# SSD decay matrices: work moved from the vector engine to ScalarE and GpSimd, with the causal mask relocated

A Trainium2 kernel in Tile, reviewed for correctness before it was run.

## The reference

~~~python
import math
import jax, jax.numpy as jnp
from jax import lax
import numpy as np
D_MODEL = 2048
BATCH = 1
SEQ = 256
DEPTH = 1
CHUNK = 64
PLE_DIM = 256
NORM_EPS = 1e-6
SSD_HEADS = 16
SSD_HEAD_DIM = 64
SSD_WIDTH = SSD_HEADS * SSD_HEAD_DIM
SSD_GROUPS = 2
SSD_STATE = 128
SSD_CONV = 4
SSD_CONV_CH = SSD_WIDTH + 2 * SSD_GROUPS * SSD_STATE
GLA_HEADS = 4
GLA_DK = 128
GLA_DV = 256
GLA_WIDTH = GLA_HEADS * GLA_DV
GLA_GATE_RANK = 16
GLA_GATE_NORMALIZER = 16.0
MIX_WIDTH = SSD_WIDTH + GLA_WIDTH
D_FF = 5632
FFN_CONV = 3
IN_SIZES = (SSD_WIDTH, SSD_WIDTH, SSD_GROUPS * SSD_STATE, SSD_GROUPS * SSD_STATE, SSD_HEADS,
            GLA_HEADS * GLA_DK, GLA_HEADS * GLA_DK, GLA_WIDTH, GLA_WIDTH, GLA_GATE_RANK)
IN_COLS = sum(IN_SIZES)
kernel_name = "hymba_ssd_gla_convffn_ple"
def _split_points(sizes):
    pts, acc = [], 0
    for s in sizes[:-1]:
        acc += s
        pts.append(acc)
    return pts
def _rmsnorm(x, g):
    xf = x.astype(jnp.float32)
    y = xf * lax.rsqrt(jnp.mean(xf * xf, axis=-1, keepdims=True) + NORM_EPS)
    return (y * g.astype(jnp.float32)).astype(x.dtype)
def _causal_dwconv(u, w, b):
    k, s = w.shape[0], u.shape[1]
    up = jnp.pad(u, ((0, 0), (k - 1, 0), (0, 0)))
    out = b
    for j in range(k):
        out = out + up[:, j:j + s] * w[j]
    return out
def _chunk_scan(decay, inc):
    def step(h, xs):
        d, u = xs
        return d * h + u, h
    h0 = jnp.zeros_like(inc[:, 0])
    _, h_prev = lax.scan(step, h0, (jnp.moveaxis(decay, 1, 0), jnp.moveaxis(inc, 1, 0)))
    return jnp.moveaxis(h_prev, 0, 1)
def _ssd_mixer(xs, z, bm, cm, dt_raw, conv_w, conv_b, dt_bias, a_log, d_skip, norm_g):
    f32 = jnp.float32
    b, s, _ = xs.shape
    nc = s // CHUNK
    r = SSD_HEADS // SSD_GROUPS
    xbc = jax.nn.silu(_causal_dwconv(jnp.concatenate([xs, bm, cm], axis=-1), conv_w, conv_b))
    xs, bm, cm = jnp.split(xbc, [SSD_WIDTH, SSD_WIDTH + SSD_GROUPS * SSD_STATE], axis=-1)
    x = xs.astype(f32).reshape(b, nc, CHUNK, SSD_GROUPS, r, SSD_HEAD_DIM)
    bc = bm.astype(f32).reshape(b, nc, CHUNK, SSD_GROUPS, SSD_STATE)
    cc = cm.astype(f32).reshape(b, nc, CHUNK, SSD_GROUPS, SSD_STATE)
    dt = jax.nn.softplus(dt_raw.astype(f32) + dt_bias.astype(f32)).reshape(b, nc, CHUNK, SSD_GROUPS, r)
    a = dt * (-jnp.exp(a_log.astype(f32))).reshape(SSD_GROUPS, r)
    a_cs = jnp.cumsum(a, axis=2)
    xdt = x * dt[..., None]
    a_t = jnp.moveaxis(a_cs, 2, -1)
    mask = jnp.tril(jnp.ones((CHUNK, CHUNK), dtype=bool))
    decay = jnp.exp(jnp.where(mask, a_t[..., :, None] - a_t[..., None, :], -jnp.inf))
    cb = jnp.einsum('bclgn,bcsgn->bcgls', cc, bc)
    y_diag = jnp.einsum('bcgls,bcgrls,bcsgrp->bclgrp', cb, decay, xdt)
    states = jnp.einsum('bcsgn,bcsgr,bcsgrp->bcgrpn', bc, jnp.exp(a_cs[:, :, -1:] - a_cs), xdt)
    h_prev = _chunk_scan(jnp.exp(a_cs[:, :, -1])[..., None, None], states)
    y_off = jnp.einsum('bclgn,bcgrpn,bclgr->bclgrp', cc, h_prev, jnp.exp(a_cs))
    y = y_diag + y_off + x * d_skip.astype(f32).reshape(SSD_GROUPS, r, 1)
    y = y.reshape(b, s, SSD_WIDTH) * jax.nn.silu(z.astype(f32))
    y = _rmsnorm(y.reshape(b, s, SSD_GROUPS, SSD_WIDTH // SSD_GROUPS),
                 norm_g.reshape(SSD_GROUPS, SSD_WIDTH // SSD_GROUPS)).reshape(b, s, SSD_WIDTH)
    return y.astype(z.dtype)
def _gla_mixer(q, k, v, g_out, gk_low, gk_up, gk_bias, norm_g):
    f32 = jnp.float32
    b, s, _ = q.shape
    nc = s // CHUNK
    q = q.astype(f32).reshape(b, nc, CHUNK, GLA_HEADS, GLA_DK) * (GLA_DK ** -0.5)
    k = k.astype(f32).reshape(b, nc, CHUNK, GLA_HEADS, GLA_DK)
    v = v.astype(f32).reshape(b, nc, CHUNK, GLA_HEADS, GLA_DV)
    gk = jax.nn.log_sigmoid((gk_low @ gk_up + gk_bias).astype(f32)) / GLA_GATE_NORMALIZER
    bcum = jnp.cumsum(gk.reshape(b, nc, CHUNK, GLA_HEADS, GLA_DK), axis=2)
    q_e = q * jnp.exp(bcum)
    k_e = k * jnp.exp(-bcum)
    mask = jnp.tril(jnp.ones((CHUNK, CHUNK), dtype=bool))
    attn = jnp.where(mask, jnp.einsum('bclhd,bcshd->bchls', q_e, k_e), 0.0)
    o = jnp.einsum('bchls,bcshv->bclhv', attn, v)
    kv = jnp.einsum('bcshd,bcshv->bchdv', k * jnp.exp(bcum[:, :, -1:] - bcum), v)
    s_prev = _chunk_scan(jnp.exp(bcum[:, :, -1])[..., None], kv)
    o = o + jnp.einsum('bclhd,bchdv->bclhv', q_e, s_prev)
    o = _rmsnorm(o, norm_g)
    o = o.reshape(b, s, GLA_WIDTH) * jax.nn.silu(g_out.astype(f32))
    return o.astype(g_out.dtype)
def _normal(k, shape, scale):
    return jax.random.normal(k, shape, jnp.float32) * scale
def setup_inputs(seed: int = 0) -> dict:
    key = jax.random.key(seed)
    ks = jax.random.split(key, 24)
    dt = jnp.exp(jax.random.uniform(ks[6], (DEPTH, SSD_HEADS), jnp.float32)
                 * (math.log(0.1) - math.log(0.001)) + math.log(0.001))
    return {
        "x": _normal(ks[0], (BATCH, SEQ, D_MODEL), 1.0),
        "p": _normal(ks[1], (DEPTH, BATCH, SEQ, PLE_DIM), 1.0),
        "norm_mix": 1.0 + _normal(ks[2], (DEPTH, D_MODEL), 0.02),
        "w_in": _normal(ks[3], (DEPTH, D_MODEL, IN_COLS), D_MODEL ** -0.5),
        "ssd_conv_w": _normal(ks[4], (DEPTH, SSD_CONV, SSD_CONV_CH), SSD_CONV ** -0.5),
        "ssd_conv_b": _normal(ks[5], (DEPTH, SSD_CONV_CH), 0.02),
        "ssd_dt_bias": dt + jnp.log(-jnp.expm1(-dt)),
        "ssd_a_log": jnp.log(jax.random.uniform(ks[7], (DEPTH, SSD_HEADS), jnp.float32, 1.0, 16.0)),
        "ssd_d": 1.0 + _normal(ks[8], (DEPTH, SSD_HEADS), 0.02),
        "ssd_norm": 1.0 + _normal(ks[9], (DEPTH, SSD_WIDTH), 0.02),
        "gla_gk_up": _normal(ks[10], (DEPTH, GLA_GATE_RANK, GLA_HEADS * GLA_DK), GLA_GATE_RANK ** -0.5),
        "gla_gk_bias": _normal(ks[11], (DEPTH, GLA_HEADS * GLA_DK), 0.02),
        "gla_norm": 1.0 + _normal(ks[12], (DEPTH, GLA_DV), 0.02),
        "w_out": _normal(ks[13], (DEPTH, MIX_WIDTH, D_MODEL), MIX_WIDTH ** -0.5),
        "norm_ffn": 1.0 + _normal(ks[14], (DEPTH, D_MODEL), 0.02),
        "ffn_w_up": _normal(ks[15], (DEPTH, D_MODEL, 2 * D_FF), D_MODEL ** -0.5),
        "ffn_conv_w": _normal(ks[16], (DEPTH, FFN_CONV, 2 * D_FF), FFN_CONV ** -0.5),
        "ffn_conv_b": _normal(ks[17], (DEPTH, 2 * D_FF), 0.02),
        "ffn_w_down": _normal(ks[18], (DEPTH, D_FF, D_MODEL), D_FF ** -0.5),
        "norm_ple": 1.0 + _normal(ks[19], (DEPTH, D_MODEL), 0.02),
        "ple_w_gate": _normal(ks[20], (DEPTH, D_MODEL, D_MODEL), D_MODEL ** -0.5),
        "ple_w_proj": _normal(ks[21], (DEPTH, PLE_DIM, D_MODEL), PLE_DIM ** -0.5),
        "norm_final": 1.0 + _normal(ks[22], (D_MODEL,), 0.02),
    }
def reference(x, p, norm_mix, w_in, ssd_conv_w, ssd_conv_b, ssd_dt_bias, ssd_a_log, ssd_d,
              ssd_norm, gla_gk_up, gla_gk_bias, gla_norm, w_out, norm_ffn, ffn_w_up,
              ffn_conv_w, ffn_conv_b, ffn_w_down, norm_ple, ple_w_gate, ple_w_proj, norm_final):
    split_pts = _split_points(IN_SIZES)
    for i in range(DEPTH):
        h = _rmsnorm(x, norm_mix[i])
        proj = h @ w_in[i]
        (s_x, s_z, s_b, s_c, s_dt, g_q, g_k, g_v, g_g, g_gk) = jnp.split(proj, split_pts, axis=-1)
        y_ssd = _ssd_mixer(s_x, s_z, s_b, s_c, s_dt, ssd_conv_w[i], ssd_conv_b[i],
                           ssd_dt_bias[i], ssd_a_log[i], ssd_d[i], ssd_norm[i])
        y_gla = _gla_mixer(g_q, g_k, g_v, g_g, g_gk, gla_gk_up[i], gla_gk_bias[i], gla_norm[i])
        mix = jnp.concatenate([y_ssd, y_gla], axis=-1) @ w_out[i]
        x = x + mix.astype(x.dtype)
        h = _rmsnorm(x, norm_ffn[i])
        u = _causal_dwconv(h @ ffn_w_up[i], ffn_conv_w[i], ffn_conv_b[i])
        gate, val = jnp.split(u, [D_FF], axis=-1)
        x = x + ((jax.nn.silu(gate) * val) @ ffn_w_down[i]).astype(x.dtype)
        pg = jax.nn.sigmoid(_rmsnorm(x, norm_ple[i]) @ ple_w_gate[i])
        x = x + (pg * (p[i] @ ple_w_proj[i])).astype(x.dtype)
    return _rmsnorm(x, norm_final)
_first_inputs = setup_inputs
def setup_inputs(seed=0):
    import zlib
    import numpy as np
    out = dict(_first_inputs(seed))
    spreads = {}
    factors = {'ssd_conv_b': 3.436,
     'ssd_d': 8.0,
     'ssd_norm': 4.993,
     'gla_gk_bias': 8.0,
     'gla_norm': 8.0,
     'norm_ffn': 4.788,
     'ffn_conv_b': 5.035,
     'norm_ple': 8.0,
     'norm_final': 2.833}
    for name, (base, spread) in spreads.items():
        noise = np.random.default_rng([zlib.crc32(name.encode()), seed]).standard_normal(out[name].shape)
        drawn = base * np.exp(spread * noise) if base else spread * noise
        out[name] = __import__('jax').numpy.asarray(drawn.astype(out[name].dtype))
    for name, factor in factors.items():
        out[name] = (out[name] * factor).astype(out[name].dtype)
    return out
_narrow_inputs = setup_inputs
def setup_inputs(seed=0):
    out = dict(_narrow_inputs(seed))
    wider = {'ssd_d': 3.95, 'ssd_norm': 3.19, 'gla_norm': 3.6, 'norm_ple': 12.0, 'norm_final': 3.17}
    for name, times in wider.items():
        mean = out[name].mean()
        out[name] = (mean + times * (out[name] - mean)).astype(out[name].dtype)
    return out
_drawn_inputs = setup_inputs
def setup_inputs(seed=0):
    import zlib
    import numpy as np
    out = dict(_drawn_inputs(seed))
    spreads = {}
    factors = {}
    for name, (base, spread) in spreads.items():
        noise = np.random.default_rng([zlib.crc32(name.encode()), seed]).standard_normal(out[name].shape)
        drawn = base * np.exp(spread * noise) if base else spread * noise
        out[name] = __import__('jax').numpy.asarray(drawn.astype(out[name].dtype))
    for name, factor in factors.items():
        out[name] = (out[name] * factor).astype(out[name].dtype)
    return out
~~~

## The kernel before

This version passed the check below.

Parts that the change does not touch are left out, as marked.

~~~python
from contextlib import ExitStack
import numpy as np
import concourse.bass as bass
import concourse.tile as tile
from concourse import mybir
from concourse._compat import with_exitstack
F32 = mybir.dt.float32
F32R = mybir.dt.float32r
I32 = mybir.dt.int32
AF = mybir.ActivationFunctionType
ALU = mybir.AluOpType
PSUM = bass.MemoryType.PSUM
T = 256
KT = 16
EPS = 1e-6
RSQRT_SEED = 1597463007.0
CH = 2048
HC = 1024
CW = 512
EXTRA = 24
WIDE = 6
VB = 352
VCH = 4 * VB
PRIO = 250
UPH = 22
N_PROJ = 2
N_V = 12
N_A = 36
N_OUT = 16
N_UP = 44
N_DN = 22
N_GATE = 16
OFF_PROJ = 0
OFF_V = OFF_PROJ + N_PROJ
OFF_A = OFF_V + N_V
OFF_OUT = OFF_A + N_A
OFF_F0 = OFF_OUT + N_OUT
OFF_F1 = OFF_F0 + N_UP + N_DN
OFF_GATE = OFF_F1 + N_UP + N_DN
N_CHUNK = OFF_GATE + N_GATE
TICK = 4
PLAN = [("v", i) for i in range(4)]
# ... lines 43 to 48 left out
COLS = {"conv": 0, "z": 1024, "q": 2576, "k": 3088, "g": 4624}
# ... lines 50 to 53 left out
ORDER = _order()
P_GMIX, P_GFFN, P_GPLE, P_GFIN = 0, 16, 32, 48
P_CW = 64
P_CB = P_CW + 48
P_DTB = P_CB + 12
P_ALOG = P_DTB + 16
P_D = P_ALOG + 16
P_SN = P_D + 8
P_GN = P_SN + 8
P_FW = P_GN + 2
P_FB = P_FW + 264
NPRM = P_FB + 88
C_ID, C_ONE, C_TRI, C_T64, C_U = 0, 128, 256, 384, 512
NCST = 640
# ... lines 68 to 73 left out
SEQ_UP = steps(2 * UPH, KT, 4)
SEQ_DN = steps(16, UPH, 5)
@with_exitstack
def trunk(ctx, tc, wst, wv, xin, pin, prm_d, cst_d, gku_d, out):
    nc = tc.nc
    V, S, G, PE = nc.vector, nc.scalar, nc.gpsimd, nc.tensor
    const = ctx.enter_context(tc.tile_pool(name="const", bufs=1))
    rpool = ctx.enter_context(tc.tile_pool(name="rpool", bufs=4))
    wpool = ctx.enter_context(tc.tile_pool(name="wpool", bufs=5))
    apool = ctx.enter_context(tc.tile_pool(name="apool", bufs=KT))
    gpool = ctx.enter_context(tc.tile_pool(name="gpool", bufs=24))
    small = ctx.enter_context(tc.tile_pool(name="small", bufs=1))
    dram = ctx.enter_context(tc.tile_pool(name="dram", bufs=1, space=bass.MemoryType.DRAM))
    pm = ctx.enter_context(tc.tile_pool(name="pm", bufs=4, space=PSUM))
    px = ctx.enter_context(tc.tile_pool(name="px", bufs=4, space=PSUM))
    ctx.enter_context(tc.manual_schedule(engines={mybir.EngineType.PE}))
    def slot(dtype=F32, shape=(128, 512)):
        return gpool.tile(list(shape), dtype, name="slot")
    def tmp():
        return small.tile([128, T], F32, name="tmp", bufs=10)
    def pmt():
        return pm.tile([128, 512], F32, name="pm_t")
    def pxt():
        return px.tile([128, 512], F32, name="px_t")
    def v3(ap, n):
        return ap.rearrange("p (a b) -> p a b", a=n)
    now = [0]
    tasks = []
    done = {}
    def tick():
        now[0] += 1
        for t in list(tasks):
            if t[0] <= now[0]:
                d = next(t[1], None)
                if d == 0:
                    continue
                if d is None:
                    tasks.remove(t)
                else:
# ... lines 113 to 125 left out
    def raw_tile():
        return rpool.tile([128, CH], F32, name="raw")
# ... lines 128 to 137 left out
    def prepare(raw, ci, n):
        half = width(ci) // 2
        parts = []
        for h in range(2):
            hi = wpool.tile([128, HC], F32R, name="whi")
            lo = wpool.tile([128, HC], F32R, name="wlo")
            for o in range(0, half, half // n):
# ... lines 145 to 147 left out
                V.tensor_tensor(out=lo[:, sl], in0=raw[:, rs], in1=hi[:, sl].bitcast(F32),
                                op=ALU.subtract)
            parts.append((hi, lo))
        return parts
# ... lines 152 to 181 left out
    def combine(ps):
# ... lines 183 to 185 left out
        return t
    def project(base, seq, acts, n_k, evac, single=None):
        ps = {}
        wt = None
        for n, (m, k) in enumerate(seq):
            if n % 16 == 0:
                wt = chunk(base + n // 16)
            if k == 0:
                ps[m] = pmt()
# ... lines 195 to 204 left out
    def split_scaled(src, gcol):
        a = apool.tile([128, 2, T], F32R, name="xg")
        S.activation(out=a[:, 0, :], in_=src, func=AF.Copy, scale=gcol)
        V.scalar_tensor_tensor(out=a[:, 1, :], in0=src, scalar=gcol,
                               in1=a[:, 0, :].bitcast(F32), op0=ALU.mult, op1=ALU.subtract)
        return a
    def split(src):
        a = slot(F32R, (128, 2, T))
        S.copy(out=a[:, 0, :], in_=src)
        V.tensor_tensor(out=a[:, 1, :], in0=src, in1=a[:, 0, :].bitcast(F32), op=ALU.subtract)
        return a
    class SumSq:
        def __init__(self):
            self.acc = small.tile([128, T], F32, name="acc", bufs=3)
            self.n = 0
        def add(self, src):
            if self.n == 0:
                S.activation(out=self.acc, in_=src, func=AF.Square)
            else:
                t = tmp()
                S.activation(out=t, in_=src, func=AF.Square)
                V.tensor_tensor(out=self.acc, in0=self.acc, in1=t, op=ALU.add)
            self.n += 1
        def token(self, width):
# ... lines 229 to 232 left out
            v = small.tile([128, 2], F32, name="rv", bufs=2)
            V.tensor_scalar(out=v, in0=ps[:, 0:2], scalar1=1.0 / width, scalar2=EPS,
                            op0=ALU.mult, op1=ALU.add)
            r = small.tile([128, 2], F32, name="rr", bufs=4)
            t = small.tile([128, 2], F32, name="rt", bufs=2)
# ... lines 238 to 241 left out
                                       op1=ALU.mult)
                V.tensor_tensor(out=t, in0=t, in1=v, op=ALU.mult)
                V.scalar_tensor_tensor(out=r, in0=t, scalar=1.5, in1=r, op0=ALU.add, op1=ALU.mult)
            return r
        def spread(self, r):
            rh = small.tile([128, 2], F32R, name="rh2", bufs=2)
            V.tensor_copy(out=rh, in_=r)
            rl = small.tile([128, 2], F32R, name="rl2", bufs=2)
            V.tensor_tensor(out=rl, in0=r, in1=rh.bitcast(F32), op=ALU.subtract)
            ds = []
            for p in (rh, rl):
                d = small.tile([128, T], F32R, name="diag", bufs=4)
                for c in range(2):
                    S.mul(out=d[:, c * 128:(c + 1) * 128], in_=ident,
                          mul=p[:, c:c + 1].bitcast(F32))
                ds.append(d)
            return ds
        def rows(self, ds):
            ps = pxt()
            for i, d in enumerate(ds):
                PE.matmul(ps[:, 0:T], lhsT=ones_r, rhs=d, start=i == 0, stop=i == 1)
            return ps[:, 0:T]
    def norm_task(sq, width, then, lag=6):
        with tc.high_priority(offset=2 * PRIO):
            r = sq.token(width)
            d = sq.spread(r)
        yield lag
        ps = sq.rows(d)
        keep = small.tile([128, T], F32, name="rb", bufs=2)
        S.copy(out=keep, in_=ps)
        then(r, keep)
    prm = const.tile([128, NPRM], F32, name="prm")
    x = const.tile([128, KT, T], F32, name="x")
    cst = const.tile([128, NCST], F32, name="cst")
    ident = cst[:, C_ID:C_ID + 128]
    ones = cst[:, C_ONE:C_ONE + 128]
    tri = cst[:, C_TRI:C_TRI + 128]
    t64 = cst[:, C_T64:C_T64 + 128]
    usuf = cst[:, C_U:C_U + 128]
    warm = slot(mybir.dt.bfloat16)
    V.memset(warm, 0.0)
    wps = pxt()
    for _ in range(9):
        PE.matmul(wps, lhsT=warm[:, 0:128], rhs=warm, start=True, stop=True)
    p_sb = slot()
    dma(p_sb, pin)
    raws = [raw_tile() for _ in range(2)]
    for a, b in ((0, 256), (256, 512), (512, 1024), (1024, 1536), (1536, 2048)):
        fetch(raws[0], 0, a, b)
    fetch(raws[1], 1, 0, HC)
    fetch(raws[1], 1, HC, CH)
    dma(prm[:, 0:P_CW], prm_d[:, 0:P_CW])
    for i in range(4):
        dma(x[:, 4 * i:4 * i + 4, :], xin[:, 4 * i:4 * i + 4, :])
        raws.append(raw_tile())
        fetch(raws[-1], OFF_V + i, 0, VCH // 2)
        fetch(raws[-1], OFF_V + i, VCH // 2, VCH)
    dma(cst, cst_d)
    p_s = [split(p_sb[:, k * T:(k + 1) * T]) for k in range(2)]
    ready[0] = prepare(raws[0], 0, 4)
    ready[1] = prepare(raws[1], 1, 2)
    pp = dram.tile([128, KT * T], F32, name="pp")
    proj = []
    stores = []
    for m in range(KT):
        wt = ready[m // 8]
        if m % 2 == 0:
            ps = pmt() if m % 4 == 0 else pxt()
        for k in range(2):
            mm3(ps[:, (m % 2) * T:(m % 2 + 1) * T], wt, (m % 8) * 2 + k, p_s[k], k == 0, k == 1)
        if m % 2 == 1:
            proj.append((m, ps))
    xa = []
    for i in range(4):
        xa += [split_scaled(x[:, k, :], pcol(P_GMIX + k)) for k in range(4 * i, 4 * i + 4)]
        ready[N_PROJ + i] = prepare(raws[2 + i], OFF_V + i, 2)
        if i < 2:
            with tc.high_priority(offset=PRIO):
                fetch_ahead(N_PROJ + 4 + i)
    def store_proj(m, ps):
        t = slot()
        if m % 4 == 1:
            S.copy(out=t, in_=ps)
        else:
            V.tensor_copy(out=t, in_=ps)
        stores.append((pp[:, (m - 1) * T:(m + 1) * T], t))
    for a in proj:
        store_proj(*a)
    ones_r = const.tile([128, 128], F32R, name="ones_r")
    cbh = const.tile([128, 12], F32, name="cbh")
    nega = const.tile([128, 32], F32, name="nega")
    gates_in = []
    def late_loads():
        dma(prm[:, P_CW:], prm_d[:, P_CW:])
        gku = slot()
        dma(gku[0:96, :], gku_d)
        gates_in.append(gku)
    sq_mix = SumSq()
    state = {}
    pend = []
    def late_work():
        for k in range(KT):
            sq_mix.add(x[:, k, :])
        S.copy(out=ones_r, in_=ones)
        S.mul(out=cbh, in_=prm[:, P_CB:P_CB + 12], mul=0.5)
        al = small.tile([128, 32], F32, name="al")
        V.tensor_copy(out=v3(al, 2),
                      in_=prm[:, P_ALOG:P_ALOG + 16].unsqueeze(1).broadcast_to([128, 2, 16]))
        S.activation(out=nega, in_=al, func=AF.Exp)
    def flush():
        if "rb" in state:
            for f in pend:
                f()
            pend.clear()
    def in_norm(r, keep):
        rt = const.tile([128, 2], F32, name="rtk")
        V.tensor_copy(out=rt, in_=r)
        rh = const.tile([128, T], F32, name="rh")
        S.mul(out=rh, in_=keep, mul=0.5)
        state["rb"], state["rt"], state["rh"] = keep, rt, rh
        mark("rt", 2)
        flush()
    def half_silu(c, out):
        t = tmp()
        S.activation(out=t, in_=c, func=AF.Tanh)
        V.scalar_tensor_tensor(out=out, in0=t, scalar=1.0, in1=c, op0=ALU.add, op1=ALU.mult)
    gk_in = const.tile([128, 2, 3, 32], F32, name="gk_in")
    G.memset(gk_in, 0.0)
    G.memset(gk_in[:, :, :, 16], 1.0)
    dta = const.tile([128, 32], F32, name="dta")
    a_tm = const.tile([128, 32], F32, name="a_tm")
    cs = const.tile([128, 32], F32, name="cs")
    csd = dram.tile([2, 16 * 128], F32, name="csd")
    esuf = const.tile([128, 32], F32, name="esuf")
    dtg = const.tile([128, 64], F32, name="dtg")
    gk_fm = [None, None]
    gv = [const.tile([128, 1024], F32, name=f"gv{c}") for c in range(2)]
    def ev_v(b, ps):
        for c in range(2):
            rt = state["rt"][:, c:c + 1]
            if b == 0:
                S.mul(out=dtg[:, c * 32:(c + 1) * 32], in_=ps[c][:, 0:32], mul=rt)
                S.mul(out=gv[c][:, 0:VB - 32], in_=ps[c][:, 32:VB], mul=rt)
            else:
                S.mul(out=gv[c][:, b * VB - 32:(b + 1) * VB - 32], in_=ps[c][:, 0:VB], mul=rt)
        mark(("v", b))
    def gates():
        yield from wait(("v", 0))
        V.tensor_copy(out=gk_in[:, :, :, 0:16],
                      in_=v3(dtg, 2)[:, :, 0:16].unsqueeze(2).broadcast_to([128, 2, 3, 16]))
        gku = gates_in.pop()[0:96, :]
        gku_r = slot(F32R)[0:96, :]
        S.copy(out=gku_r, in_=gku)
        V.tensor_tensor(out=gku_r[32:64, :], in0=gku[32:64, :], in1=gku_r[32:64, :].bitcast(F32),
                        op=ALU.subtract)
        def st(name):
            return small.tile([128, 32], F32, name=name)
        xr = st("dx")
        V.tensor_tensor(out=v3(xr, 2), in0=v3(dtg, 2)[:, :, 16:32],
                        in1=prm[:, P_DTB:P_DTB + 16].unsqueeze(1).broadcast_to([128, 2, 16]),
                        op=ALU.add)
        ab = st("dab")
        S.activation(out=ab, in_=xr, func=AF.Abs)
        e = st("de")
        S.activation(out=e, in_=ab, func=AF.Exp, scale=-1.0)
        d = st("dd")
        V.tensor_scalar(out=d, in0=e, scalar1=2.0, scalar2=None, op0=ALU.add)
        V.reciprocal(out=d, in_=d)
        s = st("ds")
        V.tensor_tensor(out=s, in0=e, in1=d, op=ALU.mult)
        q = st("dq")
        V.tensor_tensor(out=q, in0=s, in1=s, op=ALU.mult)
        r = st("dr")
        V.tensor_scalar(out=r, in0=q, scalar1=1.0 / 19.0, scalar2=None, op0=ALU.mult)
        for n in (17, 15, 13, 11, 9, 7, 5, 3):
            V.scalar_tensor_tensor(out=r, in0=r, scalar=1.0 / n, in1=q, op0=ALU.add, op1=ALU.mult)
        V.scalar_tensor_tensor(out=r, in0=r, scalar=1.0, in1=s, op0=ALU.add, op1=ALU.mult)
        V.tensor_scalar(out=r, in0=r, scalar1=2.0, scalar2=None, op0=ALU.mult)
        V.scalar_tensor_tensor(out=dta, in0=xr, scalar=0.0, in1=r, op0=ALU.max, op1=ALU.add)
        V.scalar_tensor_tensor(out=a_tm, in0=dta, scalar=-1.0, in1=nega, op0=ALU.mult,
                               op1=ALU.mult)
        yield 5
        ps = pxt()
        for c in range(2):
            PE.matmul(ps[0:16, c * 128:(c + 1) * 128], lhsT=a_tm[:, c * 16:(c + 1) * 16], rhs=tri,
                      start=True, stop=True)
        rows = small.tile([16, T], F32, name="csr")
        S.copy(out=rows, in_=ps[0:16, 0:T])
        for c in range(2):
            nc.gpsimd.dma_start(out=csd[c].rearrange("(h t) -> h t", h=16),
                                in_=rows[:, c * 128:(c + 1) * 128])
        ps = pxt()
        PE.matmul(ps[:, 0:16], lhsT=usuf, rhs=a_tm[:, 0:16], start=True, stop=True)
        PE.matmul(ps[:, 16:48], lhsT=tri, rhs=a_tm, start=True, stop=True)
        S.activation(out=esuf[:, 0:16], in_=ps[:, 0:16], func=AF.Exp)
        V.tensor_copy(out=cs, in_=ps[:, 16:48])
        yield 2
        pt = pxt()
        for c in range(2):
            PE.transpose(pt[0:96, c * 128:(c + 1) * 128],
                         gk_in[:, c, :, :].rearrange("p r k -> p (r k)"), ident)
        gkl = slot(F32R)[0:96, 0:T]
        S.copy(out=gkl, in_=pt[0:96, 0:T])
        V.tensor_tensor(out=gkl[64:96, :], in0=pt[64:96, 0:T], in1=gkl[64:96, :].bitcast(F32),
                        op=ALU.subtract)
        run64 = slot()
        G.memset(run64, 1.0)
        G.memset(v3(run64, 8)[:, :, 0], 0.0)
        yield 4
        ga = []
        for b in range(2):
            gp = pxt()
            for j in range(2):
                h = 2 * b + j
                PE.matmul(gp[:, j * T:(j + 1) * T], lhsT=gku_r[:, h * 128:(h + 1) * 128], rhs=gkl,
                          start=True, stop=True)
            ga.append(slot())
            S.activation(out=ga[b], in_=gp, func=AF.Abs)
            gk_fm[b] = slot()
            V.tensor_scalar(out=gk_fm[b], in0=gp, scalar1=0.0, scalar2=None, op0=ALU.min)
        for b in range(2):
            S.activation(out=ga[b], in_=ga[b], func=AF.Exp, scale=-1.0)
        for b in range(2):
            i = S.activation(out=ga[b], in_=ga[b], func=AF.Ln, bias=1.0)
            if b == 0:
                tc.keep_in_program_order(i)
            V.tensor_tensor(out=ga[b], in0=gk_fm[b], in1=ga[b], op=ALU.subtract)
            V.tensor_tensor_scan(gk_fm[b], run64, ga[b], 0.0, ALU.mult, ALU.add)
        mark("gk", 5)
        yield 2
    ssd_x = [None] * 8
    bT = slot()
    cT = slot()
    def ev_conv(i, ps):
        v = combine(ps)
        V.tensor_tensor(out=v, in0=v, in1=state["rh"], op=ALU.mult)
        c = tmp()
        S.activation(out=c, in_=v, func=AF.Identity, scale=pcol(P_CW + 36 + i),
                     bias=cbh[:, i:i + 1])
        for s in (1, 2, 3):
            V.scalar_tensor_tensor(out=c[:, s:], in0=v[:, :T - s],
                                   scalar=pcol(P_CW + 12 * (3 - s) + i), in1=c[:, s:],
                                   op0=ALU.mult, op1=ALU.add)
        if i < 8:
            if i % 2 == 0:
                state["xs"] = slot()
            ssd_x[i] = state["xs"][:, (i % 2) * T:(i % 2 + 1) * T]
            half_silu(c, ssd_x[i])
        elif i < 10:
            half_silu(c, bT[:, (i - 8) * T:(i - 7) * T])
        else:
            half_silu(c, cT[:, (i - 10) * T:(i - 9) * T])
        mark(("conv", i), 12 if i >= 8 else 17)
    cb = {}
    mt = {}
    xdt = {}
    hst = {}
    ssd_y = [None] * 8
    def ssd_bc():
        s = slot()
        ps = pxt()
        for g in range(2):
            for c in range(2):
                j = g * 2 + c
                tk = slice(g * T + c * 128, g * T + c * 128 + 128)
                PE.matmul(ps[:, j * 128:(j + 1) * 128], lhsT=bT[:, tk], rhs=cT[:, tk],
                          start=True, stop=True)
                cb[g, c] = s[:, j * 128:(j + 1) * 128]
        S.copy(out=s, in_=ps)
        G.affine_select(out=v3(s, 4), in_=v3(s, 4), pattern=[[0, 4], [1, 128]],
                        compare_op=ALU.is_ge, fill=0.0, base=0, channel_multiplier=-1)
    b_tm = slot()
    def ssd_bt():
        pt = pxt()
        for g in range(2):
            PE.transpose(pt[:, g * 128:(g + 1) * 128], bT[:, g * T:g * T + 128], ident)
        S.copy(out=b_tm[:, 0:256], in_=pt[:, 0:256])
    dsrc = {}
    cexp = {}
    def decay_src(hg, c):
        t = slot()
        nc.gpsimd.dma_start(out=t, in_=csd[c, hg * 512:(hg + 1) * 512].partition_broadcast(128))
        dsrc[hg, c] = t
    def decay(hg, c):
        e = dsrc.pop((hg, c))
        if c == 1:
            ce = slot()
            S.activation(out=ce, in_=e, func=AF.Exp)
            g = hg // 2
            V.tensor_tensor(out=v3(ce, 4), in0=v3(ce, 4),
                            in1=cT[:, g * T + 128:g * T + 256].unsqueeze(1)
                            .broadcast_to([128, 4, 128]), op=ALU.mult)
            cexp[hg] = ce
        for j in range(4):
            i = c * 16 + hg * 4 + j
            V.tensor_scalar(out=e[:, j * 128:(j + 1) * 128], in0=e[:, j * 128:(j + 1) * 128],
                            scalar1=cs[:, i:i + 1], scalar2=0.0, op0=ALU.subtract, op1=ALU.min)
        S.activation(out=e, in_=e, func=AF.Exp)
        V.tensor_tensor(out=v3(e, 4), in0=v3(e, 4),
                        in1=cb[hg // 2, c].unsqueeze(1).broadcast_to([128, 4, 128]), op=ALU.mult)
        mt[hg, c] = e
    def ssd_xdt(g, c):
        ps = pxt()
        for j in range(4):
            PE.transpose(ps[:, j * 128:(j + 1) * 128],
                         ssd_x[g * 4 + j][:, c * 128:(c + 1) * 128], ident)
        t = slot()
        V.tensor_tensor(
            out=v3(t, 8), in0=v3(ps, 8),
            in1=dta[:, c * 16 + g * 8:c * 16 + g * 8 + 8].unsqueeze(2).broadcast_to([128, 8, 64]),
            op=ALU.mult)
        xdt[g, c] = t
        if c == 0:
            u = slot()
            V.tensor_tensor(out=v3(u, 8), in0=v3(t, 8),
                            in1=esuf[:, g * 8:g * 8 + 8].unsqueeze(2).broadcast_to([128, 8, 64]),
                            op=ALU.mult)
            hst[g] = u
    def ssd_state(g):
        ps = pxt()
        PE.matmul(ps, lhsT=b_tm[:, g * 128:(g + 1) * 128], rhs=hst[g], start=True, stop=True)
        h = slot()
        S.copy(out=h, in_=ps)
        hst[g] = h
    def ssd_out(g, h):
        ps = pxt()
        for j in range(2):
            for c in range(2):
                for part in range(1 + c):
                    for sub in range(2):
                        hd = 2 * (2 * h + j) + sub
                        o = ps[sub * 64:(sub + 1) * 64, j * T + c * 128:j * T + (c + 1) * 128]
                        wd = slice((hd % 4) * 128, (hd % 4 + 1) * 128)
                        src = hst[g] if part else xdt[g, c]
                        m = cexp[g * 2 + hd // 4] if part else mt[g * 2 + hd // 4, c]
                        PE.matmul(o, lhsT=src[:, hd * 64:(hd + 1) * 64], rhs=m[:, wd],
                                  start=part == 0, stop=part == c)
        for j in range(2):
            i = g * 4 + 2 * h + j
            V.scalar_tensor_tensor(out=ssd_x[i], in0=ssd_x[i], scalar=pcol(P_D + i),
                                   in1=ps[:, j * T:(j + 1) * T], op0=ALU.mult, op1=ALU.add)
            ssd_y[i] = ssd_x[i]
    def ssd_front():
        yield from gates()
        yield from wait(*[("conv", 8 + i) for i in range(4)])
        ssd_bc()
        yield 1
        ssd_bt()
        for g in range(2):
            order = [(hg, c) for hg in (2 * g, 2 * g + 1) for c in range(2)]
            if g == 1:
                yield from wait(("y", 0))
            decay_src(*order[0])
            decay_src(*order[1])
            yield 6
            for i, o in enumerate(order):
                yield 4
                decay(*o)
                if i < 2:
                    decay_src(*order[i + 2])
            mark(("mt", g))
    def ssd_rest():
        for g in range(2):
            yield from wait("gk", *[("conv", 4 * g + i) for i in range(4)])
            ssd_xdt(g, 0)
            yield 2
            ssd_xdt(g, 1)
            yield 5
            ssd_state(g)
            yield from wait(("mt", g))
            for h in range(2):
                ssd_out(g, h)
                yield 2
            mark(("y", g), 1)
    ssd_sq = {}
    mix = [None] * 16
    def ev_z(i, ps):
        assert ("y", i // 4) in done
        zz = combine(ps)
        V.tensor_tensor(out=zz, in0=zz, in1=state["rh"], op=ALU.mult)
        sz = tmp()
        half_silu(zz, sz)
        V.tensor_tensor(out=ssd_y[i], in0=ssd_y[i], in1=sz, op=ALU.mult)
        if i % 4 == 0:
            ssd_sq[i // 4] = SumSq()
        ssd_sq[i // 4].add(ssd_y[i])
        mark(("z", i), 12)
    def ssd_norm():
        for g in range(2):
            yield from wait(("z", 4 * g + 3))
            def then(r, keep):
                for i in range(4 * g, 4 * g + 4):
                    y = ssd_y[i]
                    V.scalar_tensor_tensor(out=y, in0=y, scalar=pcol(P_SN + i), in1=keep,
                                           op0=ALU.mult, op1=ALU.mult)
                    mix[i] = split(y)
            yield from norm_task(ssd_sq[g], 512, then, 14)
    gq = [slot(), slot()]
    gk = [slot(), slot()]
    gla = {}
    def ev_qk(dst, i, ps, sc):
        t = dst[i // 2][:, (i % 2) * T:(i % 2 + 1) * T]
        V.scalar_tensor_tensor(out=t, in0=combine(ps), scalar=sc, in1=state["rb"],
                               op0=ALU.mult, op1=ALU.mult)
    def gla_scale(h):
        bc = gk_fm[h // 2][:, (h % 2) * T:(h % 2 + 1) * T]
        be = small.tile([128, 4], F32, name="be", bufs=2)
        V.tensor_scalar(out=be, in0=v3(bc, 4)[:, :, 63], scalar1=1.0 / 16.0, scalar2=None,
                        op0=ALU.mult)
        q = gq[h // 2][:, (h % 2) * T:(h % 2 + 1) * T]
        k = gk[h // 2][:, (h % 2) * T:(h % 2 + 1) * T]
        s1 = slot()
        e, qe = s1[:, 0:T], s1[:, T:2 * T]
        s2 = slot()
        ke, kd = s2[:, 0:T], s2[:, T:2 * T]
        s3 = slot()
        k1, q1 = s3[:, 0:128], s3[:, 128:256]
        S.activation(out=e, in_=bc, func=AF.Exp, scale=1.0 / 16.0)
        S.activation(out=ke, in_=bc, func=AF.Exp, scale=-1.0 / 16.0)
        for j in range(3):
            S.activation(out=kd[:, j * 64:(j + 1) * 64], in_=bc[:, j * 64:(j + 1) * 64],
                         func=AF.Exp, scale=-1.0 / 16.0, bias=be[:, j:j + 1])
        V.tensor_tensor(out=qe, in0=q, in1=e, op=ALU.mult)
        V.tensor_tensor(out=ke, in0=k, in1=ke, op=ALU.mult)
        V.tensor_tensor(out=kd[:, 0:192], in0=k[:, 0:192], in1=kd[:, 0:192], op=ALU.mult)
        V.tensor_scalar(out=k1[:, 0:64], in0=kd[:, 0:64], scalar1=e[:, 127:128], scalar2=None,
                        op0=ALU.mult)
        V.tensor_copy(out=k1[:, 64:128], in_=kd[:, 64:128])
        V.tensor_copy(out=v3(kd, 2)[:, :, 64:128], in_=v3(ke, 2)[:, :, 64:128])
        V.tensor_copy(out=q1[:, 0:64], in_=qe[:, 128:192])
        V.tensor_scalar(out=q1[:, 64:128], in0=qe[:, 192:256], scalar1=e[:, 191:192], scalar2=None,
                        op0=ALU.mult)
        gla[h] = (qe, ke, kd, k1, q1)
    def gla_attn(h):
        qe, ke, kd, k1, q1 = gla.pop(h)
        pa = pxt()
        for t in range(2):
            o, q0 = t * 256, t * 128
            for half, kk in enumerate((ke, kd)):
                w = slice(half * 64, half * 64 + 64)
                PE.matmul(pa[:, o:o + 128][:, w], lhsT=kk[:, q0:q0 + 128],
                          rhs=qe[:, q0:q0 + 128][:, w], start=True, stop=True)
        PE.matmul(pa[:, 128:256], lhsT=k1, rhs=q1, start=True, stop=True)
        at = slot(F32, (128, 384))
        S.copy(out=at, in_=pa[:, 0:384])
        atv = v3(at, 3)[:, 0::2, :]
        G.affine_select(out=atv, in_=atv, pattern=[[0, 2], [1, 128]], compare_op=ALU.is_ge,
                        fill=0.0, base=0, channel_multiplier=-1)
        gla["at", h] = at
        mark(("at", h))
    def gla_out(h):
        at = gla.pop(("at", h))
        so = slot()
        sq = SumSq()
        for vt in range(2):
            ps = pxt()
            vs = slice(h * 256 + vt * 128, h * 256 + vt * 128 + 128)
            PE.matmul(ps[:, 0:256], lhsT=gv[0][:, vs], rhs=at[:, 0:256], start=True, stop=False)
            PE.matmul(ps[:, 128:256], lhsT=gv[1][:, vs], rhs=at[:, 256:384], start=False, stop=True)
            o = so[:, vt * T:(vt + 1) * T]
            S.copy(out=o, in_=ps[:, 0:T])
            sq.add(o)
        gla["o", h] = so
        gla["sq", h] = sq
    def gla_token(h):
        sq = gla["sq", h]
        gla["d", h] = sq.spread(sq.token(256))
    def gla_norm(h):
        r = gla["sq", h].rows(gla["d", h])
        so = gla["o", h]
        for vt in range(2):
            o = so[:, vt * T:(vt + 1) * T]
            S.mul(out=o, in_=o, mul=pcol(P_GN + vt))
            V.tensor_tensor(out=o, in0=o, in1=r, op=ALU.mult)
    def gla_front():
        yield from wait("gk")
        for h in range(5):
            if h < 4:
                yield from wait(("k", h))
                gla_scale(h)
                yield 2
            if h > 0:
                gla_attn(h - 1)
            yield 4
    def gla_back():
        for b in range(2):
            yield from wait(("v", b + 1))
            for h in (2 * b, 2 * b + 1):
                yield from wait(("at", h))
                gla_out(h)
                yield 4
            for h in (2 * b, 2 * b + 1):
                gla_token(h)
# ... lines 735 to 749 left out
    def ev_in(kind, i, ps):
# ... lines 751 to 759 left out
        else:
            ev_g(i, ps)
    vps = None
    for ci, (kind, i) in enumerate(PLAN):
        if ci == 0:
# ... lines 765 to 820 left out
    sq_ffn = SumSq()
    xf = [None] * KT
    project(OFF_OUT, SEQ16, mix, KT, residual(sq_ffn, P_GFFN, xf))
    state.clear()
# ... lines 825 to 839 left out
    def ev_up(half):
        def evac(n, ps):
# ... lines 842 to 845 left out
            c = tmp()
            S.activation(out=c, in_=v, func=AF.Identity, scale=pcol(P_FW + 176 + ch),
                         bias=pcol(P_FB + ch))
            for s in (1, 2):
                V.scalar_tensor_tensor(out=c[:, s:], in0=v[:, :T - s],
                                       scalar=pcol(P_FW + 88 * (2 - s) + ch), in1=c[:, s:],
                                       op0=ALU.mult, op1=ALU.add)
            if w == 0:
                S.activation(out=c, in_=c, func=AF.Silu)
                conv[j] = c
            else:
                V.tensor_tensor(out=c, in0=c, in1=conv.pop(j), op=ALU.mult)
                hid[j] = split(c)
        return delayed(evac)
    sq_ple = None
    xg = [None] * KT
    norm_then(sq_ffn)
    for half in range(2):
        base = OFF_F0 if half == 0 else OFF_F1
        project(base, SEQ_UP, xf, KT, ev_up(half))
        if half == 0:
            project(base + N_UP, SEQ_DN, hid, UPH, add_res)
        else:
            sq_ple = SumSq()
            project(base + N_UP, SEQ_DN, hid, UPH, residual(sq_ple, P_GPLE, xg))
    state.clear()
    sq_fin = SumSq()
    emb = {}
    fin = [None] * 8
    def load_emb(m):
        if m < KT:
# ... lines 877 to 881 left out
    def ev_gate(m, ps):
# ... lines 883 to 888 left out
        V.tensor_tensor(out=u, in0=u, in1=state["rb"], op=ALU.mult)
        S.activation(out=u, in_=u, func=AF.Sigmoid)
        V.tensor_tensor(out=u, in0=u, in1=emb[m], op=ALU.mult)
        V.tensor_tensor(out=x[:, m, :], in0=x[:, m, :], in1=u, op=ALU.add)
# ... lines 893 to 896 left out
    def ev_last(ps):
# ... lines 898 to 900 left out
        for h in halves:
            V.tensor_tensor(out=u[:, h], in0=ps[:, h], in1=state["rb"][:, h], op=ALU.mult)
            S.activation(out=u[:, h], in_=u[:, h], func=AF.Sigmoid)
        warm_sqrt = small.tile([128, 1], F32, name="be", bufs=2)
        tc.keep_in_program_order(
            S.activation(out=warm_sqrt, in_=emb[m][:, 0:1], func=AF.Square))
        tc.keep_in_program_order(S.activation(out=warm_sqrt, in_=warm_sqrt, func=AF.Sqrt))
        for h in halves:
            V.tensor_tensor(out=u[:, h], in0=u[:, h], in1=emb[m][:, h], op=ALU.mult)
# ... lines 910 to 940 left out
    with tc.high_priority(offset=PRIO):
        v, t = [small.tile([128, 2], F32, name=n, bufs=2) for n in ("rv", "rt")]
        r0, r = [small.tile([128, 2], F32, name="rr", bufs=4) for _ in range(2)]
        V.tensor_scalar(out=v, in0=st[:, 0:2], scalar1=1.0 / 2048, scalar2=EPS, op0=ALU.mult,
                        op1=ALU.add)
        V.reciprocal(out=t, in_=v)
        S.activation(out=r0, in_=t, func=AF.Sqrt)
        V.scalar_tensor_tensor(out=t, in0=r0, scalar=-0.5, in1=r0, op0=ALU.mult, op1=ALU.mult)
        V.tensor_tensor(out=t, in0=t, in1=v, op=ALU.mult)
        V.scalar_tensor_tensor(out=r, in0=t, scalar=1.5, in1=r0, op0=ALU.add, op1=ALU.mult)
    res = [raw_tile() for _ in range(2)]
    for q in (1, 2, 0, 3):
        for c in range(2):
# ... lines 954 to 957 left out
            else:
                V.tensor_scalar(out=o, in0=src, scalar1=r[:, c:c + 1], scalar2=None, op0=ALU.mult)
            nc.sync.dma_start(out=out[c][:, q * 512:(q + 1) * 512], in_=o)
def _tiles(w):
    k, m = w.shape
    return w.reshape(k // 128, 128, m // 128, 128).transpose(2, 0, 1, 3)
def _layout(inputs):
# ... lines 965 to 989 left out
    dn = _tiles(a["ffn_w_down"][0])
    for h, base in ((0, OFF_F0), (1, OFF_F1)):
        u = up[:, h].transpose(1, 0, 2, 3, 4).reshape(N_UP, KT, 128, 128)
        put(base, u, SEQ_UP)
        put(base + N_UP, dn[:, h * UPH:(h + 1) * UPH], SEQ_DN)
    put(OFF_GATE, _tiles(a["ple_w_gate"][0]), SEQ16)
    xin = np.ascontiguousarray(a["x"][0].T.reshape(16, 128, T).transpose(1, 0, 2))
# ... lines 997 to 1009 left out
    i = np.arange(128)
    le = (i[:, None] <= i[None, :]).astype(f)
    same = (i[:, None] // 64 == i[None, :] // 64).astype(f)
    cst = np.concatenate([np.eye(128, dtype=f), np.ones((128, 128), f), le, le * same,
                          (i[:, None] > i[None, :]).astype(f)], axis=1)
    return [("wst", wst), ("wv", np.ascontiguousarray(w_v)), ("xin", xin), ("pin", pin), ("prm", np.ascontiguousarray(prm)),
            ("cst", cst), ("gku", np.ascontiguousarray(gku))]
def kernel(**inputs):
# ... lines 1018 to 1021 left out
    for name, a in _layout(inputs):
        arrays[f"in_{name}_dram"] = a
        args.append(nc.dram_tensor(f"in_{name}_dram", a.shape, mybir.dt.from_np(a.dtype),
                                   kind="ExternalInput").ap())
    args.append(nc.dram_tensor("out_0_dram", (2, 128, 2048), F32, kind="ExternalOutput").ap())
# ... lines 1027 to 1034 left out
~~~

## The change

The change takes load off the vector engine in the SSD decay path. The cumulative sums are stored negated in `cs`, so each 128-column block becomes one ScalarE `Exp` with a per-partition bias, replacing a vector subtract-and-min followed by an `Exp`. The causal mask moves from the `C·B` products in `ssd_bc` to the exponentiated decay tile in `decay`. Entries above the causal boundary are replaced by zero there, before the tile is multiplied by `cb`.

~~~diff
--- before.py
+++ after.py
@@ -433,9 +433,9 @@
         ps = pxt()
         PE.matmul(ps[:, 0:16], lhsT=usuf, rhs=a_tm[:, 0:16], start=True, stop=True)
         PE.matmul(ps[:, 16:48], lhsT=tri, rhs=a_tm, start=True, stop=True)
         S.activation(out=esuf[:, 0:16], in_=ps[:, 0:16], func=AF.Exp)
-        V.tensor_copy(out=cs, in_=ps[:, 16:48])
+        V.tensor_scalar(out=cs, in0=ps[:, 16:48], scalar1=-1.0, scalar2=None, op0=ALU.mult)
         yield 2
         pt = pxt()
         for c in range(2):
             PE.transpose(pt[0:96, c * 128:(c + 1) * 128],
@@ -507,10 +507,8 @@
                 PE.matmul(ps[:, j * 128:(j + 1) * 128], lhsT=bT[:, tk], rhs=cT[:, tk],
                           start=True, stop=True)
                 cb[g, c] = s[:, j * 128:(j + 1) * 128]
         S.copy(out=s, in_=ps)
-        G.affine_select(out=v3(s, 4), in_=v3(s, 4), pattern=[[0, 4], [1, 128]],
-                        compare_op=ALU.is_ge, fill=0.0, base=0, channel_multiplier=-1)
     b_tm = slot()
     def ssd_bt():
         pt = pxt()
         for g in range(2):
@@ -533,11 +531,12 @@
                             .broadcast_to([128, 4, 128]), op=ALU.mult)
             cexp[hg] = ce
         for j in range(4):
             i = c * 16 + hg * 4 + j
-            V.tensor_scalar(out=e[:, j * 128:(j + 1) * 128], in0=e[:, j * 128:(j + 1) * 128],
-                            scalar1=cs[:, i:i + 1], scalar2=0.0, op0=ALU.subtract, op1=ALU.min)
-        S.activation(out=e, in_=e, func=AF.Exp)
+            blk = e[:, j * 128:(j + 1) * 128]
+            S.activation(out=blk, in_=blk, func=AF.Exp, bias=cs[:, i:i + 1])
+        G.affine_select(out=v3(e, 4), in_=v3(e, 4), pattern=[[0, 4], [1, 128]],
+                        compare_op=ALU.is_ge, fill=0.0, base=0, channel_multiplier=-1)
         V.tensor_tensor(out=v3(e, 4), in0=v3(e, 4),
                         in1=cb[hg // 2, c].unsqueeze(1).broadcast_to([128, 4, 128]), op=ALU.mult)
         mt[hg, c] = e
     def ssd_xdt(g, c):
~~~

## The check

The check is the build for the chip, then a run in the instruction-level simulator with its race detector on. The run must end, and the outputs must be finite and agree with the reference within bounds. The ways it can end:

A. it passes
B. a data race: two accesses to the same memory (SBUF, PSUM or DRAM) that nothing orders, a PSUM bank conflict among them
C. a semaphore race: a wait that different increments can meet, or an increment or clear that is not ordered with a wait and can change what the wait sees
D. deadlock or hang: instructions wait on each other for ever, whether the build finds the cycle, the simulator stops, or the run times out
E. NaN or inf turns up in an output or on the way
F. wrong values: finite, but they differ from the reference by more than the check allows
G. a read of memory that was never written or still holds another tile's data, or an access out of bounds
H. the build refuses the kernel: no space, an operand or instruction that the hardware rules do not allow, or a check of the builder such as low-precision accumulation
I. the chip stops the program with an error

## The review, before the run

**Numerics of the unclamped `Exp` (the main risk).** The old code formed `cs_l - cs_s` and clamped it with `scalar2=0.0, op0=ALU.subtract, op1=ALU.min`, so every exponential was at most 1. The new line `S.activation(out=blk, in_=blk, func=AF.Exp, bias=cs[:, i:i + 1])` covers the whole 128×128 block. Partition is s and column is l. For l < s the argument is positive: the sum of |a| over tokens l+1 to s.

The size follows from the inputs:
- `ssd_a_log` is the log of a uniform draw from 1 to 16, so A reaches 16.
- `ssd_dt_bias` is the inverse softplus of a dt drawn log-uniformly from 0.001 to 0.1.
- The raw dt projection has a spread of about 1, so mean softplus is about 1.56 times the base dt.
- `tri` in `gates` is the full 128-row triangle (`t64` is the 64-row one), so the sum spans 127 steps.

At s=127, l=0 the argument is about 127 · 1.56 · dt · A. An fp32 `exp` overflows above 88.7, which needs dt · A above about 0.45. A head with dt=0.1 and A=16 reaches roughly 300.

Integrating over both draws gives about 13% per head. Over 16 heads, the chance that at least one overflows is about 89%. The input rescaling factors touch neither `ssd_a_log` nor `ssd_dt_bias`.

The following `G.affine_select(... fill=0.0 ...)` selects rather than multiplies. It should therefore remove an infinity before `V.tensor_tensor` uses `cb`, and the final output could be correct. The infinity would still have been written to SBUF by ScalarE and read by GpSimd. A simulator that requires finite instruction results stops at the `Exp`.

**Sign and bias.** `cs` is now `-1.0` times the PSUM cumulative sum, which is exact. The Trainium skill, "ScalarE: Activation LUTs", says scale and bias are applied before the function, so the result is exp(cs_l − cs_s). No visible code reads `cs` outside `decay`. `esuf` and `csd` come from separate matmuls and keep their sign.

**Diagonal.** The two cumulative sums come from different matmuls and may differ by about 1e-5 to 1e-4. Without the min the diagonal can slightly exceed 1, which is harmless.

**Mask.** The pattern `[[0, 4], [1, 128]]` with `channel_multiplier=-1` and `is_ge` keeps l − s ≥ 0 in each of four blocks. That is the layout of `e` (four heads, l inside). `cb` is now unmasked, but its only visible reader is the multiply in `decay`, after the mask. The unmasked `cb` values are finite.

**Ordering.** For c=1, `cexp` is computed from `e` (`S.activation(out=ce, in_=e, func=AF.Exp)`) before the in-place blocks overwrite it. Tile tracks that read-then-write. The DMA into `e`, four ScalarE writes, the GpSimd read-modify-write and the vector multiply form a tracked chain on one tile. The PE readers of `mt` follow the final vector write. `cs` goes from VectorE to ScalarE with a tracked dependency. No manual semaphore is involved.

**Slots and deadlock.** No tile is added or removed, and `e` is still the slot taken in `decay_src`. At most two `dsrc` slots are pending. PE program order is unchanged. GpSimd gains work between DMA issues, but `affine_select` needs no new slot.

**Engine rules.** `affine_select` acts on SBUF only. `tensor_scalar` reads a single PSUM operand and writes fp32 SBUF. The bias is an fp32 [128, 1] slice starting at partition 0, aligned with the input. All of this is legal.

**Uninitialised reads.** `e` is fully written by the broadcast DMA (512 columns). All 32 columns of `cs` are written from `ps[:, 16:48]`, which the matmul fills.

**Least trusted place:** the per-block `Exp` over non-causal entries, with nothing bounding its argument before the mask.

Chances: A 0.29, B 0.01, C 0.005, D 0.02, E 0.64, F 0.015, G 0.005, H 0.01, I 0.005.

Forecast: E

## The result

The version produced NaN or inf.

~~~text
NonfiniteError: dt.float32@slot_1700_set+128:[[512, 128], [1, 128]]_acted has 33 nonfinite elements, 0.201416015625%
~~~

## The repair

A later version passed the same check. Against the failing version:

~~~diff
--- before.py
+++ after.py
@@ -524,24 +524,24 @@
         e = dsrc.pop((hg, c))
         if c == 1:
             ce = slot()
             S.activation(out=ce, in_=e, func=AF.Exp)
             g = hg // 2
             V.tensor_tensor(out=v3(ce, 4), in0=v3(ce, 4),
                             in1=cT[:, g * T + 128:g * T + 256].unsqueeze(1)
                             .broadcast_to([128, 4, 128]), op=ALU.mult)
             cexp[hg] = ce
+        G.affine_select(out=v3(e, 4), in_=v3(e, 4), pattern=[[0, 4], [1, 128]],
+                        compare_op=ALU.is_ge, fill=-3.0e38, base=0, channel_multiplier=-1)
         for j in range(4):
             i = c * 16 + hg * 4 + j
             blk = e[:, j * 128:(j + 1) * 128]
             S.activation(out=blk, in_=blk, func=AF.Exp, bias=cs[:, i:i + 1])
-        G.affine_select(out=v3(e, 4), in_=v3(e, 4), pattern=[[0, 4], [1, 128]],
-                        compare_op=ALU.is_ge, fill=0.0, base=0, channel_multiplier=-1)
         V.tensor_tensor(out=v3(e, 4), in0=v3(e, 4),
                         in1=cb[hg // 2, c].unsqueeze(1).broadcast_to([128, 4, 128]), op=ALU.mult)
         mt[hg, c] = e
     def ssd_xdt(g, c):
         ps = pxt()
         for j in range(4):
             PE.transpose(ps[:, j * 128:(j + 1) * 128],
                          ssd_x[g * 4 + j][:, c * 128:(c + 1) * 128], ident)
         t = slot()
~~~

## Which parts matter

Each of these was run through the same check:

- only the part of the repair at lines 533 to 533 (from `for j in range(4):`) of the failing version: passed the check
- only the part of the repair at lines 537 to 538 (from `G.affine_select(out=v3(e, 4), in_=v3(e, 4), pattern=[[0, 4], [1, 128]]`) of the failing version: produced NaN or inf, as before

## Why

The fault is that the change removed the only bound on the argument of an exponential and left the masking to a select after the exponential.

In `decay`, partition s and column l of each 128-column block hold a pair of tokens. The tile `e` arrives holding the cumulative sum at l, broadcast to all partitions, and `cs` now holds the negated cumulative sum at s. So `S.activation(out=blk, in_=blk, func=AF.Exp, bias=cs[:, i:i + 1])` computes exp(cs_l − cs_s) for all 128×128 pairs.

Every step of the sum is negative: `a_tm` is `dta` times -1.0 times `nega`, and both are positive. On the causal side, l ≥ s, the argument is zero or below apart from rounding. On the other side, l < s, it is the positive sum of |a| over tokens l+1 to s, which can cover 127 tokens. fp32 `exp` overflows above about 88.7, so an average decay near 0.7 per token is enough over the longest spans. The inputs reach that: A runs to 16 and the base dt to 0.1.

The earlier version ran the same subtraction with `op0=ALU.subtract, op1=ALU.min` against `scalar2=0.0`. The non-causal side became exp(0) = 1, and the zeros in the masked `cb` then removed it. The change dropped that minimum. It relied on `G.affine_select(... fill=0.0 ...)`, which runs after all four activations.

The message fits. The access `[[512, 128], [1, 128]]` at `+128` is a 128×128 block inside a 512-column tile, so it is `blk` for j = 1. The suffix `_acted` fits a ScalarE result. Of 16384 elements, 33 are non-finite, which is the printed 0.2014%. With a uniform decay, pairs at least 120 tokens apart number 8+7+...+1 = 36, and pairs at least 121 apart number 28. Thirty-three lies between the two, which fits a block where only the longest spans overflow, at about 88.7/120 ≈ 0.74 per token. The run stopped at the activation, before the mask could matter.

The repair has two parts, and the partial runs separate them. Inserting `G.affine_select(... fill=-3.0e38 ...)` before `for j in range(4):` passes alone, with the later select still in place. Removing the later select alone fails as before. So the insertion is the cure, and the removal only drops a mask that has become redundant.

The insertion works because each non-causal element is -3.0e38, a finite fp32 value, when ScalarE adds its bias. A bias of some hundreds does not change a number of that size, and the exponential of it is zero. Nothing overflows, and the zero needed in `mt` comes straight out of `Exp`. This removes the overflow itself and does not merely hide it. The insertion also sits after the `if c == 1:` part, so `ce` still reads the unmasked `e`, which it needs at every element.

The negated `cs`, the per-block bias form and the removal of the mask in `ssd_bc` all remain in the passing version, so none of them is at fault. The slight excess over 1 that the diagonal may now show also passed.

The evidence does not settle which `(hg, c)` the named tile belongs to, how many other blocks would have overflowed, or whether the failing version's final output would have been right.

## On a chip

Probably little or no harm: the code applies `affine_select` with `fill=0.0` before the multiply, so an infinity produced by `Exp` would be replaced before it could meet `cb`, provided the select picks values and does not multiply. That rests on the order of lines in `decay` and on that proviso. No run on a chip is shown, so harmlessness is not established.

## The review in hindsight

The review named the fault, the place and the right letter. The deciding step was to follow the argument of the new `Exp` into the part that is later masked: "For l < s the argument is positive: the sum of |a| over tokens l+1 to s." It then put numbers on it, from the ranges of `ssd_a_log` and `ssd_dt_bias` and the 127-step span set by `tri`, and reached about 89% that some head overflows. Its threshold, dt · A above about 0.45, is about 0.70 per token when multiplied by its factor of 1.56, and the reported 33 elements fit that.

It also separated two questions that are easily merged: whether the final output could be finite after the select, and whether an infinity is written on the way. Its remaining weight on a pass can be read as covering the inputs not reaching the limit and the simulator not checking intermediate results. Its safe findings on sign, mask pattern, diagonal and `cs` readers agree with the passing version, which keeps all four. No real flaw shows.

## What to carry to other kernels

When a change removes a clamp before an exponential, or moves a mask from before it to after it, evaluate the argument over the elements that will be discarded as well as the ones kept. Use the input ranges and the longest span, and compare with about 88.7 for fp32. A select placed afterwards does not prevent the overflow, and this check stops at the instruction that produces it. Here, with no scale on the activation and a bias far smaller than the fill, masking the argument with a large finite negative number before the exponential gave the zeros directly, and that passed. With another scale or bias, check the sign and size of the masked argument again.
